# A change to a kernel

A Trainium2 kernel in raw Bass. Each change is traced through the code before it is run; then its result is given, and at the end why.

## The inputs

From the reference program:

~~~python
D_MODEL = 1024
BATCH = 1
SEQ = 256
DEPTH = 2
DEC_BATCH = 8
DEC_SEQ = 1
PAST_LEN = 256
PAGE_SIZE = 128
N_EVEN = (DEPTH + 1) // 2
N_ODD = DEPTH // 2
CONV_CH = D_MODEL // 2
CONV_W = 31
SB_HEADS = 8
SB_HEAD_DIM = 64
SB_WIDTH = SB_HEADS * SB_HEAD_DIM
EVEN_IN = 2 * CONV_CH + 3 * SB_WIDTH
EVEN_MIX = CONV_CH + SB_WIDTH
Q_BLOCK = 128
SB_BIAS_INIT = -6.0
RET_HEADS = 8
RET_DK = D_MODEL // RET_HEADS
RET_DV = 2 * RET_DK
RET_QK = RET_HEADS * RET_DK
RET_V = RET_HEADS * RET_DV
ODD_IN = 2 * RET_QK + 2 * RET_V
RET_CHUNK = 128
ROPE_BASE = 10000.0
D_FF = 2816
N_EXPERTS = 8
TOP_K = 2
D_FF_EXPERT = 3584
EPS = 1e-6
kernel_name = 'conv_stickbreak_retention_moe_decoder_step'
~~~

The reference program's inputs, by name, type and shape:

~~~text
x_prompt: float32 [1, 256, 1024]
x_sample: float32 [8, 1, 1024]
cache_sb_k: float32 [1, 20, 128, 8, 64]
cache_sb_v: float32 [1, 20, 128, 8, 64]
cache_conv: float32 [1, 8, 30, 512]
state_ret: float32 [1, 8, 8, 128, 256]
page_table: int32 [8, 2]
norm_mix_even: float32 [1, 1024]
w_in_even: float32 [1, 1024, 2560]
conv_w: float32 [1, 31, 512]
conv_b: float32 [1, 512]
conv_ln_g: float32 [1, 512]
conv_ln_b: float32 [1, 512]
sb_q_norm: float32 [1, 64]
sb_k_norm: float32 [1, 64]
sb_bias: float32 [1, 8]
w_out_even: float32 [1, 1024, 1024]
norm_ffn_even: float32 [1, 1024]
ffn_w_gate: float32 [1, 1024, 2816]
ffn_w_up: float32 [1, 1024, 2816]
ffn_w_down: float32 [1, 2816, 1024]
norm_mix_odd: float32 [1, 1024]
w_in_odd: float32 [1, 1024, 6144]
ret_gn_g: float32 [1, 2048]
ret_gn_b: float32 [1, 2048]
w_out_odd: float32 [1, 2048, 1024]
norm_ffn_odd: float32 [1, 1024]
router_w: float32 [1, 1024, 8]
moe_w_gate: float32 [1, 8, 1024, 3584]
moe_w_up: float32 [1, 8, 1024, 3584]
moe_w_down: float32 [1, 8, 3584, 1024]
~~~

## The kernel

This version passes the check below. Parts that the changes do not touch are left out, as marked.

~~~python
from contextlib import ExitStack
import concourse.bass as bass
from concourse import mybir
import numpy as np
F32 = mybir.dt.float32
F32R = mybir.dt.float32r
I32 = mybir.dt.int32
U32 = mybir.dt.uint32
ALU = mybir.AluOpType
ACT = mybir.ActivationFunctionType
AX = mybir.AxisListType
P = 128
D = 1024
DK = D // P
SEQ = 256
NS = 8
T = SEQ + NS
# ... lines 18 to 21 left out
W = 31
H = 8
# ... lines 24 to 30 left out
RV = 2048
EV = RV // H
# ... lines 33 to 36 left out
ZP = H * ZW
# ... lines 38 to 50 left out
CGT = -(-W // CG_N)
# ... lines 52 to 55 left out
CONST = {}
_at = 0
for _name, _n in [("ident", P), ("eps", 1), ("negtri", P), ("negones", P), ("below", P), ("ones", P), ("mean_d", P),
# ... lines 59 to 64 left out
PARAM = {}
# ... lines 66 to 79 left out
def build(nc, x_prompt, x_sample, cache_k, cache_v, cache_conv, state_ret, page_table, const, decay, param, gain_moe,
# ... lines 81 to 83 left out
    with ExitStack() as ctx:
# ... lines 85 to 97 left out
        SQ = sb("SQ", [P, DK, T])
        HT = SQ
# ... lines 100 to 108 left out
        PB = [ctx.enter_context(nc.psum_tensor(f"bank{i}", [P, 512], F32)) for i in range(8)]
        used = {}
        def region(stage, name, *shape, dt=F32, at=None):
            n = int(np.prod(shape))
            if at is None:
                at = used.get(stage, 0)
                used[stage] = at + -(-n // 8) * 8
            assert at + n <= ARENA, (stage, name, at + n)
            return nc.alloc_sbuf_tensor_at(f"{stage}_{name}", [P, *shape], dt, offset=arena_at + 4 * at)
        def full(ap):
            return ap.bitcast(F32)
        def const_(name, parts=P):
            at, n = CONST[name]
            return C[0:parts, at:at + n]
        def param_(name):
            at, n = PARAM[name]
            return R[:, at:at + n]
        ident = const_("ident")
# ... lines 127 to 132 left out
        QN_VT = region("even", "QN_VT", 2 * HP * T + NT * SBW, at=used["even"])
        QN = region("even", "QN", 2 * HP, T)
        VT = region("even", "VT", NT, SBW)
        U = region("even", "U", CT, W - 1 + SEQ)
        UF = region("even", "UF", CT, NS, W)
        CA = region("even", "CA", CT, T)
        KO = region("even", "KO", NT, SBW)
        XI = Z[:, 0:3072].rearrange("p (a b) -> p a b", b=D)
        S0 = region("even", "S0", 3, NT)
        CC = L[:, 0:1024].rearrange("p (a b) -> p a b", b=CH)
        FVE = L[:, 0:HP * T].rearrange("p (a b) -> p a b", b=T)
        SG = Z[:, 0:CT * T].rearrange("p (a b) -> p a b", b=T)
        SW = A[:, 0:CT * NS * W].rearrange("p (a b c) -> p a b c", b=NS, c=W)
        CD = QR[:, 0:CT, :]
        CQ = QR[:, CT:2 * CT, :]
        UO = KO[32:32 + W - 1, 2, :]
        US = KO[64:64 + NS, 2, :]
        SPREAD = KO[0:2 * H, 0:2, :].rearrange("p a b -> p (a b)")
        QS = RS[0:NS, :, :].rearrange("p a t -> p (a t)")[:, 0:SBW]
        KQ = A[:, 0:2 * SBW].rearrange("p (a b) -> p a b", b=SBW)
        XN = QN_VT[:, 0:3072].rearrange("p (a b) -> p a b", b=D)
        MIX = SQ
        LL = [L, nc.alloc_sbuf_tensor_at("even_L1", [P, ZP // 2 + ZS], F32, offset=rows_at)]
        DG = [x[:, at + i * CG_N * P:at + (i + 1) * CG_N * P].rearrange("p (w n) -> p w n", n=P)
              for x, at in ((A, 1056), (QR[:, :, :].rearrange("p n t -> p (n t)"), 0)) for i in range(2)]
        flat = "p a b -> p (a b)"
        LATE = [x[:, :, :].rearrange(flat)[:, i * SBW:(i + 1) * SBW]
                for x, n in ((QN, 4), (U, 2), (CA, 2)) for i in range(n)]
        HDH = region("ffn", "HDH", FT, T, dt=F32R)
        HDL = region("ffn", "HDL", FT, T, dt=F32R)
        HF = region("ffn", "HF", 2, T)
        GA = region("ffn", "GA", 2, T)
        QT = region("odd", "QT", H, T)
        KT = region("odd", "KT", H, T)
        VR = region("odd", "VR", 2, RV)
        YH = region("odd", "YH", 2 * H, T, dt=F32R)
        YL = region("odd", "YL", 2 * H, T, dt=F32R)
        DT = region("odd", "DT", H, 2 * P)
        R1 = region("odd", "R1", 2, T)
        R2 = region("odd", "R2", 2, T)
        SC = region("odd", "SC", 2, ZW)
        KD = region("odd", "KD", 2, 2 * P)
        RP = region("odd", "RP", 2, EV)
        KM = region("odd", "KM", NS * P, dt=F32R)
        OS = region("odd", "OS", H, 2 * NS)
        SB = NS * EV
        at_y = 2 * H * T + 2 * RV
        at_r = at_y + 2 * 2 * H * T + H * 2 * P
        at_sc = at_r + 4 * T
        at_km = at_sc + 2 * ZW + 2 * 2 * P + 2 * EV
        assert used["odd"] == at_km + NS * P + 2 * H * NS and 3 * T <= NS * P
        assert 4 * T + 2 * EV <= at_km - at_sc and at_r - H * 2 * P - 2 * SB >= FT * T * 2 + 4 * T
        ST = [region("odd", f"ST{i}", SB, at=at)
              for i, at in enumerate((at_r - H * 2 * P - 2 * SB, at_r - H * 2 * P - SB, at_y, at_y + SB))]
        GS = region("odd", "GS", 4, T, at=at_r)
        KS = region("odd", "KS", D, dt=F32R, at=at_r)
# ... lines 189 to 194 stand in the diff
        used["moe"] = 2 * H * T + 2 * RV
        assert (MRING - RING) * CW <= used["moe"]
        HX = region("moe", "HX", NT, D)
        XG = region("moe", "XG", D)
        XEH = region("moe", "XEH", DK, P, dt=F32R)
        XEL = region("moe", "XEL", DK, P, dt=F32R)
        SI = region("moe", "SI", 2, FW)
        AC = region("moe", "AC", 2, FW)
        ATH = region("moe", "ATH", 2, FW, dt=F32R)
        ATL = region("moe", "ATL", 2, FW, dt=F32R)
        YE = region("moe", "YE", D)
        LG = region("moe", "LG", NT, E)
        MX = region("moe", "MX", NT, 8)
        MIF = region("moe", "MIF", NT, 8)
        GE = region("moe", "GE", NT, 8)
        S2 = region("moe", "S2", 2, NT, E)
        SE = region("moe", "SE", NT, E)
        DE = region("moe", "DE", NT, E)
        DS = region("moe", "DS", 2 * NT, E)
        DF = region("moe", "DF", 2 * NT)
        DX = region("moe", "DX", 2 * NT, dt=U32)
        SS = region("moe", "SS", 2, NT)
        SM = region("moe", "SM", 3, NT)
        TI = region("moe", "TI", 8, E)
        LT = region("moe", "LT", E, E)
        M1 = region("moe", "M1", TI_N, E)
        M2 = region("moe", "M2", TI_N, E)
        LF = region("moe", "LF", T)
        EI = region("moe", "EI", TI_N + 2)
        YO = region("moe", "YO", NT, D, at=2 * H * T + 2 * RV)
        XR0 = region("moe", "XR0", D)
        OL = region("moe", "OL", NT, P)
        DL = region("moe", "DL", 24)
        DY = region("moe", "DY", 2 * NT, dt=U32)
        OM = AC[:, :, :].rearrange("p a n -> p (a n)")[:, 0:NT * P].rearrange("p (t n) -> p t n", n=P)
        GT = LF
        XR = [XR0, SQ[:, :, :].rearrange("p k t -> p (k t)")[:, D:2 * D], SPARE[3]]
        G3R = SQ[:, :, :].rearrange("p k t -> p (k t)")[:, 0:D]
        ZT = region("zero", "ZT", 512, at=at_km)
        XS = nc.dram_tensor("moe_rows_in", [TI_N * P, D], F32).ap()
        YS = nc.dram_tensor("moe_rows_out", [(MAXI + 1) * P, D], F32).ap()
        PAD = nc.dram_tensor("moe_pad", [MAXI, P], F32).ap()
        FILLS = [(XS, i) for i in range(TI_N)] + [(YS, i) for i in range(E - 1, MAXI + 1)]
        N_FILL = 16 * len(FILLS)
        s_x = sem("s_x"); s_x0 = sem("s_x0"); s_const = sem("s_const"); s_cc = sem("s_cc"); s_pt = sem("s_pt"); s_decay = sem("s_decay")
        s_ring = [sem(f"s_ring{i}") for i in range(MRING)]
        s_hi = sem("s_hi"); s_lo = sem("s_lo")
        s_kv = [sem(f"s_kv{i}") for i in range(4)]
        s_state = [sem(f"s_state{i}") for i in range(4)]
        s_turn = sem("s_turn"); s_xt = sem("s_xt"); s_sq = sem("s_sq"); s_ms = sem("s_ms"); s_rt = sem("s_rt")
        s_ht = sem("s_ht"); s_hh = sem("s_hh"); s_hl = sem("s_hl")
# ... lines 246 to 260 left out
        s_km = sem("s_km"); s_out = sem("s_out"); s_new = sem("s_new"); s_os = sem("s_os"); s_ose = sem("s_ose")
# ... lines 262 to 336 left out
        def _(sp):
# ... lines 338 to 356 left out
            sp.dma_start(XI[:, 1, :], x_prompt[0, P:SEQ, :]).then_inc(s_x, 16)
# ... lines 358 to 387 left out
            def load_expert(e, it):
                for c, (kind, f, half) in enumerate(ORDER):
# ... lines 390 to 397 left out
                    if isinstance(it, int) and c < MRING:
# ... lines 399 to 401 left out
                        elif n == RING:
# ... lines 403 to 434 left out
        def _(pool):
# ... lines 436 to 451 left out
            def spread_taps(g):
# ... lines 453 to 457 left out
                at = g // CGT * W + taps(g)[0]
                nc.gpsimd.tensor_tensor(diag(g)[:, 0:n, :],
                                        ident.rearrange("p (o n) -> p o n", o=1).to_broadcast([P, n, P]),
                                        cw[:, at:at + n].rearrange("p (w o) -> p w o", o=1).to_broadcast([P, n, P]),
# ... lines 462 to 464 left out
            pool.wait_ge(s_x0, 32)
            pool.wait_ge(s_x, 48)
            nc.gpsimd.tensor_copy(SPREAD.rearrange("p (n o) -> p n o", o=HD),
                                  ident[0:2 * H, 0:2 * H].rearrange("p (n o) -> p n o", o=1)
                                  .to_broadcast([2 * H, 2 * H, HD])).then_inc(s_zero, 1)
            pool.wait_ge(s_ht, 2)
            for g in range(6):
                spread_taps(g)
            for b in range(4, NS):
                pool.wait_ge(s_kq, b - 3)
                pages(b, cache_k)
            for g in range(6, 2 * CGT):
                spread_taps(g)
            pool.wait_ge(s_uo, 1)
            pool.dma_start(conv_prompt[0, 0], UO[:]).then_inc(s_done, 16)
            pool.wait_ge(s_uo, 2)
            pool.dma_start(conv_sample[0, :, W - 2, :], US[:]).then_inc(s_done, 16)
            pool.wait_ge(s_vev, NT)
            pool.dma_start(v_prompt[0, 0].rearrange("(a p) h d -> p a (h d)", p=P), VT[:, 0:2, :])\
                .then_inc(s_done, 16)
            pool.dma_start(v_sample[0].rearrange("b o h d -> (b o) (h d)"), VT[0:NS, 2, :]).then_inc(s_done, 16)
            pool.wait_ge(s_kto, NT)
            pool.dma_start(k_prompt[0, 0].rearrange("(a p) h d -> p a (h d)", p=P), KO[:, 0:2, :])\
                .then_inc(s_done, 16)
            pool.dma_start(k_sample[0].rearrange("b o h d -> (b o) (h d)"), KO[0:NS, 2, :]).then_inc(s_done, 16)
            pool.wait_ge(s_z, H)
            pool.wait_ge(s_qn, 2 * HP)
            for b in range(4, NS - 2):
                pages(b, cache_v)
            for b in range(4):
                pool.wait_ge(s_kq, b + 5)
                pages(b, cache_v)
            pool.wait_ge(s_cg, 2 * CGT)
            pool.wait_ge(s_ut, 1)
            pages(NS - 2, cache_v)
            pool.wait_ge(s_cd, 1)
            pages(NS - 1, cache_v)
            def state_in(h):
                pool.dma_start(ST[h % 4].rearrange("p (b e) -> p b e", e=EV),
                               state_ret[0, :, h].rearrange("b d e -> d b e")).then_inc(s_state[h % 4], 16)
            pool.wait_ge(s_done, 16 * 7)
            pool.wait_ge(s_hid, 1)
            nc.gpsimd.memset(ZT[:, :], 0.0).then_inc(s_zt, 1)
            state_in(0)
            state_in(1)
            pool.dma_start(DT[:], decay.rearrange("p (h n) -> p h n", n=2 * P)).then_inc(s_decay, 16)
            pool.wait_ge(s_down, 16)
            state_in(2)
            state_in(3)
            for h in range(H):
                pool.wait_ge(s_new, 4 * (h + 1))
                pool.dma_start(ret_sample[0, :, h].rearrange("b d e -> d b e"),
# ... lines 517 to 523 stand in the diff
                pool.dma_start(ret_prompt[0, 0, h], RP[:, h % 2, :]).then_inc(s_rpo[h % 2], 16)
            for i in range(2):
                pool.wait_ge(s_rpo[i], 16 * H // 2)
            pool.wait_ge(s_yl, 2 * H)
            pool.dma_start(G3R, gain_moe.to_broadcast([P, D])).then_inc(s_decay, 16)
            pool.wait_ge(s_yst, N_FILL)
            pool.wait_ge(s_dest, 1)
            for t in range(NT):
                pool.wait_ge(s_hx, 2 * (t + 1))
                for c in range(2):
                    pool.indirect_dma_start(XS, bass.IndirectOffsetOnAxis(ap=DX[0:TOK[t], c * NT + t:c * NT + t + 1],
                                                                          axis=0),
                                            HX[0:TOK[t], t, :], None).then_inc(s_rows, 16)
            pool.wait_ge(s_last, 1)
            pool.wait_ge(s_rows, 16 * 2 * NT)
            pool.wait_ge(s_yst, N_FILL + 16 * (MAXI - 1))
            for t in range(NT):
                for c, rows in enumerate((YO[0:TOK[t], t, :], SPARE[t][0:TOK[t], :])):
                    pool.indirect_dma_start(rows, None, YS,
                                            bass.IndirectOffsetOnAxis(ap=DY[0:TOK[t], c * NT + t:c * NT + t + 1],
                                                                      axis=0)).then_inc(s_gy[t], 16)
        @block.tensor
        def _(pe):
            mm = nc.tensor.matmul
            turn = nc.tensor.transpose
            def arrived(q):
                pe.wait_ge(s_lo, q + 1)
            def mm3(out, lh, ll, rh, rl, start, stop):
                mm(out, lh, rh, start=start, stop=False)
                mm(out, lh, rl, start=False, stop=False)
                return mm(out, ll, rh, start=False, stop=stop)
            def parts(q):
                return WH[:, q % WRING, :], WL[:, q % WRING, :]
            def sumsq(r):
                for k in range(DK):
                    if k % 2 == 0:
                        pe.wait_ge(s_sq, NT + 4 * (r - 1) + k // 2 + 1)
                    last = mm(PB[4][:, 0:T], const_("mean_d"), SQ[:, k, :], start=(k == 0), stop=(k == DK - 1))
                last.then_inc(s_ms, 1)
            def project(q, j, out, done, first=None, beside=None):
                wh, wl = (as_in(x) for x in parts(q))
                if j == 0:
                    arrived(q)
                cols = slice(j * P, (j + 1) * P)
                for k in range(DK):
                    if first is not None:
                        pe.wait_ge(s_hl, DK * first + k + 1)
                    last = mm3(out, wh[:, k, cols], wl[:, k, cols], HH[:, k, :], HL[:, k, :], k == 0, k == DK - 1)
                    if k == DK - 1:
                        last.then_inc(done, 1)
                    if beside is not None:
                        beside(k)
# ... lines 576 to 603 left out
            def turn_tokens(x, k):
                for t in range(NT):
                    last = turn(PB[4 + k % 4][:, t * P:t * P + TOK[t]],
                                x[0:TOK[t], t, k * P:(k + 1) * P], ident[0:TOK[t], 0:TOK[t]])
# ... lines 608 to 630 left out
            for c in range(CT):
                for b in range(2):
                    last = turn(PB[4 + c][:, b * 120:b * 120 + 120], CC[0:120, b, c * P:(c + 1) * P],
                                ident[0:120, 0:120])
# ... lines 635 to 645 left out
            for n in range(HP):
                pe.wait_ge(s_qks, n + 1)
                project(C_EVEN + 8 + n // 2, n % 2, PB[n][:, 0:T], s_vp)
                if n == 0:
                    pe.wait_ge(s_qks, 2 * HP)
                    for i in range(2 * HP):
                        last = mm(PB[6][0:2 * H, 0:T], heads[:, 2 * H - 2 - 2 * i:4 * H - 2 - 2 * i], SQ[:, i, :],
# ... lines 653 to 655 left out
            for t in range(NT):
                for j in range(HP):
                    last = turn(PB[t][0:TOK[t], j * P:(j + 1) * P], FVE[:, j, t * P:t * P + TOK[t]], ident)
                last.then_inc(s_vt, 1)
            pe.wait_ge(s_qks, 2 * HP)
            for c in range(CT):
                last = turn(PB[4][0:W - 1, c * P:(c + 1) * P], U[:, c, SEQ:SEQ + W - 1], ident)
            last.then_inc(s_ut, 1)
            for c in range(CT):
                last = turn(PB[5][0:NS, c * P:(c + 1) * P], UF[:, c, :, W - 1], ident)
            last.then_inc(s_ut, 1)
            def conv(g):
# ... lines 668 to 673 left out
                for i, w in enumerate(taps(g)):
                    last = mm(PB[4][:, c % 2 * SEQ:(c % 2 + 1) * SEQ], diag(g)[:, i, :], U[:, c, w:w + SEQ],
# ... lines 676 to 679 left out
            for n in range(2 * HP):
# ... lines 681 to 685 left out
                mm(PB[6 + n % 2][:, 0:T], SPREAD[:, n * P:(n + 1) * P], RS[0:2 * H, 1, :],
                   start=True, stop=True).then_inc(s_qms, 1)
            pe.wait_ge(s_qn, HP)
            for j in range(HP):
                last = turn(PB[3][0:NS, j * P:(j + 1) * P], QN[:, j, SEQ:T], ident)
            last.then_inc(s_qs, 1)
            pe.wait_ge(s_qn, 2 * HP)
            for t in range(NT):
                pe.wait_ge(s_vev, t + 1)
                for j in range(HP):
                    last = turn(PB[t][0:TOK[t], j * P:(j + 1) * P], QN[:, HP + j, t * P:t * P + TOK[t]], ident)
                last.then_inc(s_ktm, 1)
            def scores_even(h):
                if h < NT:
                    pe.wait_ge(s_kto, h + 1)
                elif h == NT:
# ... lines 702 to 706 left out
                mm(PB[h % 4][:, 0:SEQ], k[:, 0:P], q[:, 0:SEQ], start=True, stop=True)
                mm(PB[h % 4][:, SEQ:ZW], k[:, P:SEQ], q[:, P:SEQ], start=True, stop=True).then_inc(s_z, 1)
            def spread_q(b):
                if b >= 3:
                    pe.wait_ge(s_kq, b - 2)
                mm(PB[5 + b % 3][:, 0:SBW], C[0:NS, b:b + 1].to_broadcast([NS, P]), QS[:], start=True, stop=True)\
# ... lines 713 to 729 left out
            def suffix(h):
# ... lines 731 to 736 left out
                if h < H:
                    lk = Z[:, h * ZW:(h + 1) * ZW]
                    mm(PB[h % 4][:, 0:ZW], const_("negtri"), lk, start=True, stop=False)
                    mm(PB[h % 4][:, P:SEQ], const_("negones"), lk[:, SEQ:ZW], start=False, stop=True)\
                        .then_inc(s_suf, 1)
                else:
                    lk = Z[:, ZP:ZP + ZS]
                    mm(PB[h % 4][:, 0:ZS], const_("negtri"), lk, start=True, stop=False)
                    mm(PB[h % 4][:, 0:ZS // 2], const_("negones"), lk[:, ZS // 2:ZS], start=False, stop=True)\
# ... lines 746 to 753 left out
            def attend(h):
# ... lines 755 to 758 left out
                mm(out[:, 0:SEQ], VT[:, 0, h * HD:(h + 1) * HD], a[:, 0:SEQ], start=True, stop=False)
                mm(out[:, P:SEQ], VT[:, 1, h * HD:(h + 1) * HD], a[:, SEQ:ZW], start=False, stop=True)\
# ... lines 761 to 766 left out
            for c in range(CT):
                last = mm(PB[4][:, 0:T], const_("mean_ch"), CA[:, c, :], start=(c == 0), stop=(c == CT - 1))
# ... lines 769 to 771 left out
            for b in range(NS):
                if b == 2:
                    pe.wait_ge(s_cq, 1)
                    for c in range(CT):
                        last = mm(PB[2][:, 0:T], const_("mean_ch"), CQ[:, c, :], start=(c == 0), stop=(c == CT - 1))
                    last.then_inc(s_cv, 1)
                if b < 4:
                    pe.wait_ge(s_kv[b], 32 * 3)
            for b in range(NS):
                if b < 4:
                    pe.wait_ge(s_kv[b], 32 * 3)
                else:
                    pe.wait_ge(s_state[b - 4], 32)
                for hp in range(HP):
                    for g in range(PAGES):
                        at = ZP + (g * NS + b) * H + 2 * hp
                        last = mm(PB[0][:, (hp * NS + b) * 2:(hp * NS + b) * 2 + 2],
                                  (KV[:, b * PAGES + g, :] if b < 4 else LATE[(b - 4) * PAGES + g])
                                  [:, hp * P:(hp + 1) * P], A[:, at:at + 2],
                                  start=(g == 0), stop=(g == PAGES - 1))
                last.then_inc(s_avs, 1)
            pe.wait_ge(s_mixa, HP + 2)
            down(0, HH, HL, lambda k: pe.wait_ge(s_ml, k + 1))
            sumsq(1)
            project_first(C_FFN, (PB[0][:, 0:T], PB[1][:, 0:T]), s_gu, 1)
            for c in range(FF // IC):
                if c >= 2:
                    pe.wait_ge(s_hid, 2 * (c - 1))
                for g in range(1 if c == 0 else 0, 2):
                    for j in range(2):
                        project(C_FFN + 2 * c + g, j, PB[4 * (c % 2) + 2 * g + j][:, 0:T], s_gu)
            pe.wait_ge(s_hid, FT - 2)
            down(1, HDH, HDL, lambda k: pe.wait_ge(s_hdl, k + 1))
            sumsq(2)
            project_first(C_ODD, (PB[0][:, 0:T], PB[1][:, 0:T]), s_rq, 2)
            for n in range(2, 2 * H):
                if n >= 4:
                    pe.wait_ge(s_rot, n - 3)
                project(C_ODD + n // 2, n % 2, PB[n % 4][:, 0:T], s_rq)
            def turn_v(c):
                pe.wait_ge(s_rvf, 2 * c + 2)
                if c >= 1:
                    pe.wait_ge(s_rve, 2 * c)
                    pe.wait_ge(s_v3l, c)
                for t in range(NT):
                    for j in range(2):
                        out = PB[2 + t // 2][0:TOK[t], (t % 2) * IC + j * P:(t % 2) * IC + (j + 1) * P]
                        last = turn(out, FV[:, 2 * (c % 2) + j, t * P:t * P + TOK[t]], ident)
                    if t >= 1:
                        last.then_inc(s_rvt, 1)
            def outer(h, groups):
                pe.wait_ge(s_v3l, h + 1)
                pe.wait_ge(s_km, h + 1)
                for g in groups:
                    u = 4 * h + g
                    if u >= 3:
                        pe.wait_ge(s_new, u - 2)
                    for i in range(2):
                        b = 2 * g + i
# ... lines 831 to 849 stand in the diff
                elif n < 4:
                    pe.wait_ge(s_rve, 2 * H)
                    pe.wait_ge(s_v3l, H)
                elif n >= 6:
                    pe.wait_ge(s_gs, n - 1)
                project(C_ODD + 16 + n // 2, n % 2, gate_bank(n), s_g, beside=beside)
            for c in range(H + 3):
                if c < H:
                    for j in range(2):
                        n = 2 * c + j
                        if n < 2:
                            pe.wait_ge(s_rot, 2 * H - 3 + n)
                        else:
                            pe.wait_ge(s_rvf, n - 1)
                        project(C_ODD + 8 + c, j, PB[n % 2][:, 0:T], s_rv,
                                beside=samples_beside(c - 3) if c >= 3 and j == 1 else None)
                        if c >= 3 and j == 0:
                            outer(c - 3, (3,))
# ... lines 868 to 873 stand in the diff
                        last = turn(PB[4 + h // 4][0:NS, (h % 4) * P:(h % 4 + 1) * P], KT[:, h, SEQ:T], ident)
                    last.then_inc(s_ks, 1)
                if 1 <= c <= H:
                    turn_v(c - 1)
                if 2 <= c <= H + 1:
                    outer(c - 2, range(3))
# ... lines 880 to 886 stand in the diff
                else:
                    pe.wait_ge(s_sce, h - 1)
                    pe.wait_ge(s_kde, h - 1)
                    pe.wait_ge(s_rpe, h - 1)
                mm(PB[h % 2][:, 0:SEQ], KT[:, h, 0:P], QT[:, h, 0:SEQ], start=True, stop=True)
                mm(PB[h % 2][:, SEQ:ZW], KT[:, h, P:SEQ], QT[:, h, P:SEQ], start=True, stop=True).then_inc(s_sc, 1)
                for m in range(2):
                    last = turn(PB[2 + h % 2][:, m * P:(m + 1) * P], KT[:, h, m * P:(m + 1) * P], ident)
                last.then_inc(s_kt, 1)
            def values(h):
                pe.wait_ge(s_sce, h + 1)
                if h >= 1:
                    pe.wait_ge(s_oe, h)
                for j in range(2):
                    out = PB[4][:, j * SEQ:(j + 1) * SEQ]
                    v = VR[:, :, h * EV + j * P:h * EV + (j + 1) * P]
                    mm(out, v[:, 0, :], SC[:, h % 2, 0:SEQ], start=True, stop=False)
                    last = mm(out[:, P:SEQ], v[:, 1, :], SC[:, h % 2, SEQ:ZW], start=False, stop=True)
                last.then_inc(s_o, 1)
            def prompt_state(h):
                pe.wait_ge(s_kde, h + 1)
                for m in range(2):
                    last = mm(PB[2 + h % 2][:, EV:2 * EV], KD[:, h % 2, m * P:(m + 1) * P],
                              VR[:, m, h * EV:(h + 1) * EV], start=(m == 0), stop=(m == 1))
                last.then_inc(s_rp, 1)
            def mean(h):
                pe.wait_ge(s_oe, h + 1)
                if h >= 1:
                    pe.wait_ge(s_ort, h)
                for j in range(2):
                    last = mm(PB[5][:, 0:T], const_("mean_ev"), OD[:, h % 2, j, :], start=(j == 0), stop=(j == 1))
                last.then_inc(s_om, 1)
            def variance(h):
                pe.wait_ge(s_oq, h + 1)
                for j in range(2):
                    last = mm(PB[5][:, 0:T], const_("mean_ev"), OQ[:, h % 2, j, :], start=(j == 0), stop=(j == 1))
                last.then_inc(s_ov, 1)
            scores(0)
            for h in range(H):
                if h + 1 < H:
                    scores(h + 1)
                if h >= 1:
                    variance(h - 1)
                values(h)
                prompt_state(h)
                for n in gates_in(h):
                    gate_group(n)
                mean(h)
            def out_ready(k):
                if k == 2:
                    variance(H - 1)
                pe.wait_ge(s_yl, k + 1)
            pe.wait_ge(s_rpe, H)
            down(2, YH, YL, out_ready)
            def turn_rows(half):
                for t in range(NT):
                    for k in range(4):
                        last = turn(PB[4 * half + t][0:TOK[t], k * P:(k + 1) * P],
                                    XT[:, 4 * half + k, t * P:t * P + TOK[t]], ident)
                    last.then_inc(s_ht2, 1)
            def router(half):
                for k in range(4 * half, 4 * half + 4):
                    last = mm(PB[3][0:E, 0:T], RW[:, k * E:(k + 1) * E], XT[:, k, :], start=(k == 0), stop=(k == DK - 1))
# ... lines 950 to 959 left out
            for t in range(NT):
                last = turn(PB[7][0:TOK[t], P + t * E:P + (t + 1) * E], LF[0:E, t * P:t * P + TOK[t]],
                            ident[0:E, 0:E])
            last.then_inc(s_lg, 1)
            mm(PB[3][:, 0:P], const_("ones"), const_("below"), start=True, stop=True)
            pe.wait_ge(s_sel, 1)
            mm(PB[7][:, 0:NT * E], const_("below"), SE[:, :, :], start=True, stop=False)
            mm(PB[7][:, E:NT * E], const_("ones"), SE[:, 0:2, :], start=False, stop=False)
            mm(PB[7][:, 2 * E:NT * E], const_("ones"), SE[:, 0, :], start=False, stop=True)
            mm(PB[7][:, 32:32 + NT * E], const_("ones"), SE[:, :, :], start=True, stop=True).then_inc(s_lg, 1)
            pe.wait_ge(s_items, 1)
            n_items = pe.value_load(EII[0:1, TI_N:TI_N + 1], min_val=E, max_val=MAXI)
            def turn_in(it):
                pe.wait_ge(s_xl, it * 16 + 16)
                for k in range(DK):
                    last = turn(PB[k // 4][:, (k % 4) * P:(k % 4 + 1) * P], XG[:, k * P:(k + 1) * P], ident)
# ... lines 976 to 978 left out
            for t in range(NT):
                last = turn(PB[7][:, t * P:t * P + TOK[t]], OL[0:TOK[t], t, :], ident[0:TOK[t], 0:TOK[t]])
            last.then_inc(s_turn, 1)
            turn_in(0)
            with pe.Fori(0, n_items) as it:
# ... lines 984 to 999 left out
                def turn_hidden(f):
                    pe.wait_ge(s_ac, it * MSTEPS + f + 1)
                    for j in range(4):
                        last = turn(PB[6][:, j * P:(j + 1) * P], AC[:, f % 2, j * P:(j + 1) * P], ident)
# ... lines 1004 to 1037 left out
            for half in range(2):
                pe.wait_ge(s_yee, n_items * 2 + (1 + half))
                for t in range(NT):
                    mm(PB[back_bank(half, t)][0:TOK[t], :], GT[:, t * P:t * P + TOK[t]],
                       YE[:, half * 512:(half + 1) * 512], start=True, stop=True).then_inc(s_turn, 1)
        @block.scalar
        def _(act):
            func = nc.scalar.activation
            high = [0]
            def prepare(q):
                q = min(q, C_MOE - 1)
                for n in range(high[0], q + 1):
# ... lines 1050 to 1052 left out
                    func(WH[:, n % WRING, 0:size(n)], chunk(n)[:, 0:size(n)], ACT.Copy).then_inc(s_hi, 1)
                high[0] = max(high[0], q + 1)
            def norm_act(r, q):
                func(RS[:, 0, 0:1], eps, ACT.Sqrt).then_inc(s_ach, 1)
                for i in range(4):
# ... lines 1058 to 1060 left out
                    func(SQ[:, 2 * i:2 * i + 2, :], XT[:, 2 * i:2 * i + 2, :], ACT.Square).then_inc(s_sq, 1)
# ... lines 1062 to 1064 left out
                for k in range(DK):
                    act.wait_ge(s_ht, NT + DK * (r - 1) + k + 1)
                    func(HH[:, k, :], HT[:, k, :], ACT.Copy).then_inc(s_hh, 1)
# ... lines 1068 to 1073 left out
            for t in range(NT):
                rows = slice(0, TOK[t])
                came(act, t)
                func(SQ[:, :, :].rearrange("p k t -> p (k t)")[rows, 0:D], XI[rows, t, :], ACT.Square,
# ... lines 1078 to 1083 left out
            for k in range(DK):
                act.wait_ge(s_turn, k + 1)
                func(HH[:, k, :], PB[4 + k % 4][:, 0:T], ACT.Copy, scale=g0[:, k:k + 1]).then_inc(s_hh, 1)
            prepare(C_EVEN + 2)
            for c in range(CT):
                act.wait_ge(s_turn, 2 * DK + c + 1)
                func(UF[:, c, :, 0:W - 1], PB[4 + c][:, 0:NS * (W - 1)].rearrange("p (b w) -> p b w", w=W - 1),
                     ACT.Copy).then_inc(s_win, 1)
# ... lines 1092 to 1099 left out
            for n in range(2 * HP):
                act.wait_ge(s_qk, n + 1)
                func(QR[:, n, :], PB[n][:, 0:T], ACT.Copy)
                func(SQ[:, n, :], PB[n][:, 0:T], ACT.Square).then_inc(s_qks, 1)
                if n % 2:
                    prepare(C_EVEN + 7 + n // 2)
            for n in range(HP):
                act.wait_ge(s_vp, n + 1)
                func(FVE[:, n, :], PB[n][:, 0:T], ACT.Copy).then_inc(s_vfe, 1)
# ... lines 1109 to 1113 left out
            for t in range(NT):
                act.wait_ge(s_vt, t + 1)
                func(VT[0:TOK[t], t, :], PB[t][0:TOK[t], :], ACT.Copy).then_inc(s_vev, 1)
            act.wait_ge(s_ut, 1)
            func(UO[:], PB[4][0:W - 1, :], ACT.Copy).then_inc(s_uo, 1)
            act.wait_ge(s_ut, 2)
            func(US[:], PB[5][0:NS, :], ACT.Copy).then_inc(s_uo, 1)
            act.wait_ge(s_qs, 1)
            func(QS[:], PB[3][0:NS, :], ACT.Copy).then_inc(s_qse, 1)
            for t in range(NT):
                act.wait_ge(s_ktm, t + 1)
                func(KO[0:TOK[t], t, :], PB[t][0:TOK[t], :], ACT.Copy).then_inc(s_kto, 1)
# ... lines 1126 to 1150 left out
            log_keep(1)
            weights(0)
            weights(1)
            act.wait_ge(s_cg, 2 * CGT)
            for c in range(2):
                func(CA[:, c, 0:SEQ], PB[4][:, c * SEQ:(c + 1) * SEQ], ACT.Identity,
                     bias=param_("conv_b")[:, c:c + 1]).then_inc(s_conv, 1)
            act.wait_ge(s_cd, 1)
            func(CQ, CD, ACT.Square).then_inc(s_cq, 1)
            act.wait_ge(s_cv, 1)
            func(RS[:, 0, :], PB[2][:, 0:T], ACT.Sqrt, bias=eps).then_inc(s_crt, 1)
            ln_b = param_("ln_b")
            for c in range(CT):
                act.wait_ge(s_cn, c + 1)
                func(MIX[:, c, :], CD[:, c, :], ACT.Silu, bias=ln_b[:, c:c + 1]).then_inc(s_mixc, 1)
            act.wait_ge(s_mixc, CT)
            for k in range(DK):
                if k == CT:
                    act.wait_ge(s_mixa, HP + 2)
                func(HH[:, k, :], MIX[:, k, :], ACT.Copy).then_inc(s_mh, 1)
            down_act(0)
            norm_act(1, C_FFN + 2)
            for c in range(FF // IC):
                for j in range(2):
                    i = 2 * c + j
                    act.wait_ge(s_gu, 4 * c + j + 1)
                    if i >= 2:
                        act.wait_ge(s_hid, i - 1)
                    func(GA[:, j, :], PB[4 * (c % 2) + j][:, 0:T], ACT.Silu).then_inc(s_silu, 1)
                prepare(C_FFN + 2 * c + 3)
                for j in range(2):
                    act.wait_ge(s_hid, 2 * c + j + 1)
                    func(HDH[:, 2 * c + j, :], HF[:, j, :], ACT.Copy).then_inc(s_hdh, 1)
                prepare(C_FFN + 2 * c + 4)
            down_act(1)
            norm_act(2, C_ODD + 2)
            for c in range(H):
                prepare(C_ODD + c + 3)
            act.wait_ge(s_done, 16 * 7)
            def copy_v(c):
                act.wait_ge(s_rvt, 2 * c + 1)
                func(VR[:, :, c * IC:(c + 1) * IC], PB[2][:, :].rearrange("p (t n) -> p t n", n=IC), ACT.Copy)\
                    .then_inc(s_rve, 1)
                act.wait_ge(s_rvt, 2 * c + 2)
                if c >= 2:
                    act.wait_ge(s_out, 4 * (c - 1))
                func(V3[0:NS, c % 2, :], PB[3][0:NS, 0:IC], ACT.Copy)
                func(V3[64:64 + NS, c % 2, :], PB[3][0:NS, 0:IC], ACT.Copy).then_inc(s_rve, 1)
            def gate(n):
                act.wait_ge(s_g, n + 1)
                if n == 0:
                    act.wait_ge(s_km, H)
# ... lines 1203 to 1214 stand in the diff
                    for i in range(2):
                        func(KS[0:NS, i * 512:(i + 1) * 512], PB[4 + i][0:NS, :], ACT.Copy)
                        func(KS[32:32 + NS, i * 512:(i + 1) * 512], PB[4 + i][0:NS, :], ACT.Copy).then_inc(s_kse, 1)
                if 1 <= c <= H:
                    copy_v(c - 1)
                if c < H:
                    prepare(C_ODD + 8 + c + 3)
                if c == H + 1:
                    gate(0)
                    gate(1)
# ... lines 1225 to 1234 stand in the diff
                if h >= 2:
                    act.wait_ge(s_rp, h - 1)
                for m in range(2):
                    last = func(KD[:, h % 2, m * P:(m + 1) * P], PB[2 + h % 2][:, m * P:(m + 1) * P], ACT.Copy,
                                scale=kdecay[:, 2 * h + m:2 * h + m + 1])
                last.then_inc(s_kde, 1)
            def outputs(h):
                act.wait_ge(s_o, h + 1)
                if h >= 2:
                    act.wait_ge(s_yl, 2 * (h - 1))
                func(OD[:, h % 2, :, SEQ:T], OS[:, h, :].rearrange("p (j b) -> p j b", b=NS), ACT.Copy)
                func(OD[:, h % 2, :, 0:SEQ], PB[4][:, :].rearrange("p (j n) -> p j n", n=SEQ), ACT.Copy)\
                    .then_inc(s_oe, 1)
            def squares(h):
                act.wait_ge(s_od, h + 1)
                if h >= 2:
                    act.wait_ge(s_ov, h - 1)
                func(OQ[:, h % 2], OD[:, h % 2], ACT.Square).then_inc(s_oq, 1)
            def root(h):
                act.wait_ge(s_ov, h + 1)
                if h >= 2:
                    act.wait_ge(s_on, 2 * (h - 1))
                func(RS[:, h % 2, :], PB[5][:, 0:T], ACT.Sqrt, bias=eps).then_inc(s_ort, 1)
            def gated_high(h):
                if h == 0:
                    for i in range(4):
                        act.wait_ge(s_sto[i], 16 * H // 4)
                for n in (2 * h, 2 * h + 1):
                    act.wait_ge(s_y, n + 1)
                    func(YH[:, n, :], OD[:, h % 2, n % 2, :], ACT.Copy).then_inc(s_yh, 1)
            gate(3)
            decayed_keys(0)
            for h in range(H):
                if h >= 1:
                    squares(h - 1)
                if h + 1 < H:
                    decayed_keys(h + 1)
                if h >= 1:
                    root(h - 1)
                outputs(h)
                if h != 6:
                    prepare(min(C_ODD + 20 + h, C_OUTO + 2))
                for i, n in enumerate(gates_in(h)):
                    if i == 1 and h >= 1:
                        gated_high(h - 1)
                    gate(n)
                if h >= 5:
                    gated_high(h - 1)
            squares(H - 1)
            root(H - 1)
            prepare(C_OUTO + 3)
            gated_high(H - 1)
            down_act(2)
            def high_moe(it, c):
# ... lines 1289 to 1294 left out
                elif isinstance(it, int):
# ... lines 1296 to 1299 left out
                func(WH[:, q % WRING, :], chunk(q), ACT.Copy).then_inc(s_hi, 1)
# ... lines 1301 to 1312 left out
            for i in range(2 * NT):
                half, t = i // NT, i % NT
                func(XR[t][0:TOK[t], half * 512:(half + 1) * 512], PB[4 * half + t][0:TOK[t], :], ACT.Copy)\
# ... lines 1316 to 1323 left out
            def copy_in(it):
                act.wait_ge(s_xtp, it + 1)
                for i in range(2):
                    func(XEH[:, 4 * i:4 * i + 4, :], PB[i][:, :].rearrange("p (k n) -> p k n", n=P), ACT.Copy)\
                        .then_inc(s_xeh, 1)
            copy_in(0)
            with act.Fori(0, n_items) as it:
                def turned(f):
# ... lines 1332 to 1334 left out
                    func(ATH[:, f % 2, :], PB[6][:, :], ACT.Copy).then_inc(s_ate, 1)
# ... lines 1336 to 1355 left out
                for i in range(2):
                    func(YE[:, i * 512:(i + 1) * 512], PB[4 + i][:, :], ACT.Copy).then_inc(s_yee, 1)
        @block.vector
        def _(dve):
# ... lines 1360 to 1420 left out
            for c in range(CT):
                dve.wait_ge(s_sig, c + 1)
                bank = PB[4 * (c // 2) + c % 2]
                V.tensor_tensor(U[:, c, W - 1:W - 1 + SEQ], bank[:, 0:SEQ], SG[:, c, 0:SEQ], ALU.mult)
                V.tensor_tensor(UF[:, c, :, W - 1], bank[:, SEQ:T], SG[:, c, SEQ:T], ALU.mult).then_inc(s_u, 1)
# ... lines 1426 to 1433 left out
            for w in range(W):
                for c in (2, 3):
                    u = U[:, c, w:w + SEQ]
                    if w == 0:
                        V.tensor_scalar(CA[:, c, 0:SEQ], u, cw[:, c, w:w + 1], cb[:, c:c + 1], ALU.mult, ALU.add)\
                            .then_inc(s_dch, 1)
                    else:
                        dve.wait_ge(s_dch, before + 2 * (w - 1) + c - 1)
                        V.scalar_tensor_tensor(out=CA[:, c, 0:SEQ], in0=u, scalar=cw[:, c, w:w + 1],
                                               in1=CA[:, c, 0:SEQ], op0=ALU.mult, op1=ALU.add).then_inc(s_dch, 1)
# ... lines 1444 to 1452 left out
            link(V.tensor_reduce(CA[:, :, SEQ:T], SW[:], AX.X, ALU.add))
            for c in range(CT):
                last = V.tensor_scalar(CA[:, c, SEQ:T], CA[:, c, SEQ:T], cb[:, c:c + 1], None, ALU.add)
# ... lines 1456 to 1504 left out
            for hp in range(HP):
                dve.wait_ge(s_av, 2 * hp + 2)
                V.tensor_copy(MIX[:, CT + hp, 0:SEQ], PB[av_bank(hp)][:, 0:SEQ]).then_inc(s_mixa, 1)
            dve.wait_ge(s_avs, NS)
            avs = PB[0][:, 0:HP * NS * 2].rearrange("p (a b i) -> p a b i", b=NS, i=2)
            for i in range(2):
                V.tensor_copy(MIX[i * HD:(i + 1) * HD, CT:CT + HP, SEQ:T], avs[i * HD:(i + 1) * HD, :, :, i])\
# ... lines 1512 to 1541 left out
            for n in range(2 * H):
# ... lines 1543 to 1550 left out
                V.tensor_tensor((QT, KT)[g][:, h, :], R1[:, n % 2, :], R2[:, n % 2, :], ALU.add).then_inc(s_rot, 1)
# ... lines 1552 to 1565 left out
            for c in range(H + 2):
# ... lines 1567 to 1580 left out
                if c >= 2:
                    h = c - 2
                    dve.wait_ge(s_state[h % 4], 32 + 16 * (h // 4 + 1))
                    for g in range(4):
                        u = 4 * h + g
                        dve.wait_ge(s_out, u + 1)
                        s = ST[h % 4][:, g * 512:(g + 1) * 512]
                        V.scalar_tensor_tensor(out=s, in0=s, scalar=GAMMA[h], in1=PB[4 + u % 3][:, :],
                                               op0=ALU.mult, op1=ALU.add).then_inc(s_new, 1)
# ... lines 1590 to 1594 left out
            def decayed_scores(h):
# ... lines 1596 to 1598 left out
                V.tensor_tensor(SC[:, h % 2, 0:SEQ], PB[h % 2][:, 0:SEQ], DT[:, h, :], ALU.mult)
                V.tensor_tensor(SC[:, h % 2, SEQ:ZW], PB[h % 2][:, SEQ:ZW], DT[:, h, 0:P], ALU.mult)\
                    .then_inc(s_sce, 1)
            def new_state(h):
# ... lines 1603 to 1605 left out
                V.tensor_copy(RP[:, h % 2, :], PB[2 + h % 2][:, EV:2 * EV]).then_inc(s_rpe, 1)
# ... lines 1607 to 1802 left out
def tables():
    C = np.zeros((P, NCONST), np.float32)
    p = np.arange(P)
    def put(name, a):
        at, n = CONST[name]
        C[:, at:at + n] = np.broadcast_to(np.asarray(a, np.float64), (P, n))
    put("ident", np.eye(P))
# ... lines 1810 to 1818 left out
    put("mean_ev", 1.0 / EV)
    half = P // 2
    inv = np.float32(10000.0) ** (-np.linspace(0.0, 1.0, half, dtype=np.float32))
    pos = np.concatenate([np.arange(SEQ), np.full(NS, PAST)]).astype(np.float32)
# ... lines 1823 to 1828 left out
    put("kdecay", np.stack([gamma[h] ** (SEQ - 1 - (m * P + p)) for h in range(H) for m in range(2)], axis=1))
# ... lines 1830 to 1837 left out
    key, query = np.meshgrid(np.arange(SEQ), np.arange(SEQ), indexing="ij")
# ... lines 1839 to 1844 left out
_OUTS = [(1, SEQ, D), (NS, 1, D), (1, 1, SEQ, H, HD), (1, 1, SEQ, H, HD), (1, NS, 1, H, HD), (1, NS, 1, H, HD),
         (1, 1, W - 1, CH), (1, NS, W - 1, CH), (1, 1, H, P, EV), (1, NS, H, P, EV)]
# ... lines 1847 to 1879 left out
~~~

## The check

Each version is built for the chip and then run in the instruction-level simulator with its race detector on. The run must end, and the outputs must be finite and agree with the reference within bounds. A version can fail by a data race, a semaphore race, a deadlock, NaN or inf, wrong values, a read of memory that it has not written, or a refusal by the build. The simulator fills memory that was never written with NaN and refuses most reads of bytes that still belong to an earlier tile. The race detector takes semaphore waits and drains, with what follows from them, as order. Queue order serves between TensorE's matmuls and transposes, except in the row-tile case below; on another engine it does not order a compute instruction's write after an earlier compute instruction's read, whatever the distance. It also counts as data races, when nothing orders them, two engines on one PSUM bank and 32-partition quadrant, reads included; two matmuls from different row tiles of one tiling mode into one bank and quadrant; and two Pool instructions in which different Q7 cores both read or both write the same 16 partitions, the cores being counted from each operand's start partition. A wait on an engine's compute instruction covers its earlier compute instructions. Most reads of SBUF or PSUM bytes last written under another tensor's name are refused, padding included.

## Change 1, to the kernel above

~~~diff
--- before.py
+++ after.py
@@ -189,6 +189,7 @@
         GS2 = region("odd", "GS2", 3, T, at=at_km)
         FV = region("odd", "FV", 4, T, at=at_sc)
         V3 = region("odd", "V3", 2, EV, dt=F32R, at=at_sc + 4 * T)
+        OR = SQ[:, 4:8, :].rearrange("p k t -> p (k t)")[:, 0:4 * EV].rearrange("p (h n) -> p h n", h=2)
         OD = SQ[:, 0:4, :].rearrange("p (u a) t -> p u a t", u=2)
         OQ = SQ[:, 4:8, :].rearrange("p (u a) t -> p u a t", u=2)
         MORE = region("moe", "MORE", MRING - RING, CW)
@@ -517,7 +518,7 @@
                                ST[h % 4].rearrange("p (b e) -> p b e", e=EV)).then_inc(s_sto[h % 4], 16)
                 if h + 4 < H:
                     pool.wait_ge(s_sto[h % 4], 16)
-                    pool.wait_ge(s_os, h + 1)
+                    pool.wait_ge(s_os, 2 * h + 1)
                     state_in(h + 4)
             for h in range(H):
                 pool.wait_ge(s_rpe, h + 1)
@@ -831,19 +832,23 @@
                         last = mm(PB[4 + u % 3][:, i * EV:(i + 1) * EV], KM[0:96, b * P:(b + 1) * P],
                                   V3[0:96, h % 2, :], start=True, stop=True)
                     last.then_inc(s_out, 1)
-            def sample_outputs(h, first, n):
-                if first == 0:
-                    pe.wait_ge(s_new, 4 * (h + 1))
-                    if h >= 1:
-                        pe.wait_ge(s_ose, h)
-                for i in range(first, first + n):
-                    j, b = i // NS, i % NS
-                    last = mm(PB[7][:, i:i + 1], ST[h % 4][:, b * EV + j * P:b * EV + (j + 1) * P],
-                              QT[:, h, SEQ + b:SEQ + b + 1], start=True, stop=True)
-                if first + n == 2 * NS:
-                    last.then_inc(s_os, 1)
+            def sample_rows(h):
+                pe.wait_ge(s_new, 4 * (h + 1))
+                if h >= 1:
+                    pe.wait_ge(s_ose, 2 * h)
+                for r in range(2):
+                    for i in range(4):
+                        at = SEQ + 4 * r + i
+                        last = mm(PB[7][32 * i:32 * i + 32, r * EV:(r + 1) * EV], QT[:, h, at - 31:at + 1],
+                                  ST[h % 4][:, (4 * r + i) * EV:(4 * r + i + 1) * EV], start=True, stop=True)
+                last.then_inc(s_os, 1)
+            def sample_turn(h):
+                pe.wait_ge(s_ose, 2 * h + 1)
+                for n in range(4):
+                    last = turn(PB[7][:, n * P:(n + 1) * P], OR[:, h % 2, n * P:(n + 1) * P], ident)
+                last.then_inc(s_os, 1)
             def samples_beside(h):
-                return lambda k: sample_outputs(h, 4 * (k - 4), 4) if k >= 4 else None
+                return lambda k: sample_rows(h) if k == 4 else None
             def gate_group(n, beside=None):
                 if n < 2:
                     pe.wait_ge(s_rvf, 2 * H - 1 + n)
@@ -868,6 +873,8 @@
                 else:
                     outer(c - 3, (3,))
                     gate_group(min(2 * (c - H), 3), samples_beside(c - 3))
+                if c >= 3:
+                    sample_turn(c - 3)
                 if c == 0:
                     pe.wait_ge(s_rot, 2 * H)
                     for h in range(H):
@@ -880,7 +887,7 @@
                 if c == H:
                     gate_group(1)
             pe.wait_ge(s_rve, 2 * H)
-            pe.wait_ge(s_ose, H)
+            pe.wait_ge(s_ose, 2 * H)
             def scores(h):
                 if h < 2:
                     pe.wait_ge(s_gs, h + 3)
@@ -1203,12 +1210,24 @@
                 if n >= 7:
                     act.wait_ge(s_y, n - 6)
                 func(gate_tile(n), gate_bank(n), ACT.Silu).then_inc(s_gs, 1)
+            def rows_out_of(h):
+                act.wait_ge(s_os, 2 * h + 1)
+                func(OR[:, h % 2, :], PB[7][:, :], ACT.Copy).then_inc(s_ose, 1)
+            def columns_of(h):
+                act.wait_ge(s_os, 2 * h + 2)
+                func(OS[:, h, :].rearrange("p (j r i) -> p j r i", j=2, r=2),
+                     PB[7][:, :].rearrange("p (r j i w) -> p j r i w", r=2, j=2, i=4)[:, :, :, :, 31], ACT.Copy)\
+                    .then_inc(s_ose, 1)
             for c in range(H + 3):
                 if c < H:
                     for j in range(2):
                         n = 2 * c + j
                         act.wait_ge(s_rv, n + 1)
                         func(FV[:, n % 4, :], PB[n % 2][:, 0:T], ACT.Copy).then_inc(s_rvf, 1)
+                        if c >= 3 and j == 0:
+                            rows_out_of(c - 3)
+                    if c >= 3:
+                        columns_of(c - 3)
                 if c == 0:
                     act.wait_ge(s_zero, 5)
                     act.wait_ge(s_ks, 1)
@@ -1225,10 +1244,9 @@
                     prepare(C_ODD + 19)
                 elif c == H + 2:
                     gate(2)
-                if c >= 3:
-                    h = c - 3
-                    act.wait_ge(s_os, h + 1)
-                    func(OS[:, h, :], PB[7][:, 0:2 * NS], ACT.Copy).then_inc(s_ose, 1)
+                if c >= H:
+                    rows_out_of(c - 3)
+                    columns_of(c - 3)
             kdecay = const_("kdecay")
             def decayed_keys(h):
                 act.wait_ge(s_kt, h + 1)
~~~

### Trace

1. The hunks, in order.
 - Hunk 1 adds `OR`, a view of SQ slices 4 to 7: 4*264 = 1056 words, of which 1024 are taken as [P, 2, 512].
 - Hunk 2: the Pool wait before `state_in(h + 4)` moves from `s_os` h+1 to 2h+1.
 - Hunk 3: `sample_outputs` becomes `sample_rows` (8 matmuls into PB[7], one `s_os`) and `sample_turn` (4 transposes into PB[7], one `s_os`). `samples_beside` fires once, at k == 4.
 - Hunk 4: PE calls `sample_turn(c - 3)` for c >= 3, ahead of the `c == 0` block and ahead of `turn_v`.
 - Hunk 5: the PE wait after the loop becomes `s_ose` 2H.
 - Hunk 6: ACT gains `rows_out_of` and `columns_of`. For 3 <= c < H they sit in the FV part of the iteration.
 - Hunk 7: for c >= H both are called at the end of the ACT iteration.

2. Are the matmul operands in bounds and legal? `QT[:, h, at - 31:at + 1]` with r=0, i=0 has at=256 and gives columns 225..256. With r=1, i=3, at=263 and the columns are 232..263, the last of T=264. Stationary width is 32, and the moving operand is 256 words of `ST`. Output starts at partition 0, 32, 64 or 96 and takes columns 0..255 or 256..511 of one bank. The eight outputs cover all 128 partitions and 512 columns, so `rows_out_of` finds no unwritten word. The r=1 matmul clears written-bits of its quadrant, not data, as the Trainium skill's PSUM page states; nothing accumulates, so this closes.

3. Do the values land correctly? Sample b = 4r+i is the last of its 32 stationary columns, so it goes to partition 32i+31, columns r*256 + j*128 + p. Transpose n = 2r+j puts it at PB[7] partition p, column n*128 + 32i + 31. `columns_of` reads "(r j i w)" with w = 31 and writes "(j r i)", which is j*8 + b. That matches the layout read by `outputs`.

4. Does `OR` collide with another use of SQ? The first write follows `s_os` 1, which PE raises after the odd projections consumed `s_hl` for the normalised rows. A rewrite of `OR[:, h % 2]` at h+2 follows `columns_of(h)`, which waited for the transposes to finish reading. `OQ` is written by `squares` later on the same ACT queue, after the same waits. The name is SQ throughout, so no foreign bytes are read.

5. Is PB[7] ordered? `sample_rows(h)` waits `s_ose` 2h, i.e. `columns_of(h-1)`. `rows_out_of(h)` waits `s_os` 2h+1. `sample_turn(h)` waits `s_ose` 2h+1, and `columns_of(h)` waits `s_os` 2h+2. The chain alternates strictly. For h=0 the bank and quadrants are those the old matmuls already used. The definition of `gate_bank` is left out.

6. Pool: `s_os` 2h+1 comes from the last matmul reading `ST[h % 4]`. The transposes do not read ST, so refilling it then is ordered.

7. Can the queues progress at c = 3? PE: project j=0, `outer(0,(3,))`, project j=1 with `sample_rows(0)` at k=4, then `sample_turn(0)` waiting `s_ose` 1. ACT: FV for n=6, then `rows_out_of(0)` waiting `s_os` 1. Before that increment PE needs `s_rvf` 6 (n=7), given by ACT at c=2, and `s_new` 4 from DVE, fed by `s_out` 4. ACT then raises `s_ose` to 1, copies FV n=7, and `columns_of(0)` waits `s_os` 2. PE reaches the transposes with `s_ose` 1 and raises it. Afterwards PE runs `turn_v(2)` (needs `s_rvf` 6) and ACT runs `copy_v(2)`. No cycle.

8. Does c = 7 behave alike? h = 4: `rows_out_of(4)` sits in the FV part and makes `s_ose` 9; `columns_of(4)` makes it 10. PE then does `turn_v(6)`, after which `s_rvt` = 14, and ACT's `copy_v(6)` waits 13 and 14. This trip also completes.

9. What happens at c = 8 = H, where hunk 7's placement applies? PE takes the else branch: `outer(5,(3,))`, then `gate_group(0, ...)` with `sample_rows(5)`, which waits `s_ose` 10 (met) and raises `s_os` to 11. It then calls `sample_turn(5)`, whose first line is `pe.wait_ge(s_ose, 2 * h + 1)`, a wait for 11. Only after that in program order comes `if 1 <= c <= H: turn_v(c - 1)`, i.e. `turn_v(7)`.

10. Who raises `s_ose` to 11? Only `rows_out_of(5)` on ACT. In ACT's iteration 8, `c < H` is false, so the FV part is skipped. The next call is `if 1 <= c <= H: copy_v(c - 1)`, i.e. `copy_v(7)`, which opens with `act.wait_ge(s_rvt, 2 * c + 1)`: 15. `rows_out_of(5)` stands after it, under `if c >= H`. `s_rvt` stands at 14 after `turn_v(6)`; 15 comes from `turn_v(7)`, which sits behind PE's wait for `s_ose` 11. PE waits on ACT and ACT waits on PE.

11. Could another increment break the cycle? `s_rvt` is raised for t = 1 and 2 of each `turn_v`, two per call and seven calls so far: 14 exactly. `s_ose` has two per head for heads 0 to 4: 10 exactly. Each wait sits in its engine's own instruction stream, and a later instruction there cannot supply the missing count. The Trainium skill's page on hangs names unsatisfiable semaphore waits as a usual cause. In the old code PE had no wait on `s_ose` between `sample_outputs(5)` and `turn_v(7)`, so ACT's late copy was harmless.

12. Weighing: bounds, values, the `s_os`/`s_ose` chain on PB[7] and the reuse of SQ close in the printed lines. The cycle at c = 8 does not depend on timing and is reached on every schedule. The forecast is a hang with PE at `s_ose` >= 11 and ACT at `s_rvt` >= 15.

Verdict before the run: it deadlocks (chance of passing: 3 in 100).

### Result

The version deadlocked.

~~~text
DeadlockException: Deadlock detected!
simulate(): machine quiescent with 15 timeline(s) still parked — deadlock:
  Core 0: PE waits for ACT, ACT waits for PE.
  The program has branches, so an instruction said to be still to come may never run.
  Core 0: PE is stuck at I-5242 (Matmult, kernel.py:848): s_ose (Sem206) is 10 and must be >= 11. ACT I-7727 (Activation, kernel.py:1215) would add 1, but comes 4 instructions after I-7721, where ACT is stuck; 5 more instructions would add to it.
  Core 0: ACT is stuck at I-7721 (Activation, kernel.py:1199): s_rvt (Sem188) is 14 and must be >= 15. PE I-5252 (Matmult, kernel.py:820) would add 1, but comes 8 instructions after I-5242, where PE is stuck; 1 more instruction would add to it.
  Core 0: PL is stuck at I-1294 (DMACopy, kernel.py:517): s_new (Sem204) is 24 and must be >= 28. DVE I-9228 (TensorScalarPtr, kernel.py:1606) would add 1, but comes 2 instr
~~~

## Trying a fix

Steps 9 and 10 found it: PE's `s_ose` is 10 and must reach 11; ACT's `s_rvt` is 14 and must reach 15. Running `turn_v(c - 1)` before `sample_turn(c - 3)` breaks the cycle and leaves ACT's order alone; c = 9 and 10 have no `turn_v`.

~~~diff
--- before.py
+++ after.py
@@ -874,6 +874,4 @@
                     outer(c - 3, (3,))
                     gate_group(min(2 * (c - H), 3), samples_beside(c - 3))
-                if c >= 3:
-                    sample_turn(c - 3)
                 if c == 0:
                     pe.wait_ge(s_rot, 2 * H)
@@ -883,4 +881,6 @@
                 if 1 <= c <= H:
                     turn_v(c - 1)
+                if c >= 3:
+                    sample_turn(c - 3)
                 if 2 <= c <= H + 1:
                     outer(c - 2, range(3))
~~~

At c = 8, `turn_v(7)` lifts `s_rvt` to 16, ACT finishes `copy_v(7)` and `rows_out_of(5)` makes `s_ose` 11. For c = 3 to 7, `turn_v` needs only earlier `copy_v` calls, so ACT waiting in `columns_of` does not block it. Counts and space stay equal. At c = 9, `gate(0)` precedes `rows_out_of(6)` and waits `s_km` 8, likely following `s_out` 28, already issued. Values for heads 5 to 7 remain unproved, a small risk. Chance of passing: 88 in 100.

The patched version passed the check.

The pass confirms that running `turn_v(c - 1)` first cures the cycle; no wait is added, and on a chip it was not run. The move also puts heads 0 to 4's transposes behind `turn_v`, though their iterations had no cycle. The forecast's "needs only earlier `copy_v` calls" is too narrow: `turn_v` also has "pe.wait_ge(s_rvf, 2 * c + 2)", met by ACT's FV copies up to the iteration before, and "pe.wait_ge(s_v3l, c)", whose increments are in left-out lines. Its `s_km` remark guesses at left-out lines.

## Why change 1 failed

The deciding rule is in the message: an engine's stream cannot pass an unmet wait, and here each wait's increment lies behind the other engine's wait. Before the change PE had no `s_ose` wait between head 5's matmuls and `turn_v(7)`, so a late copy on ACT was harmless. A chip would hang too (not run); the Trainium skill's page on debugging hangs lists unsatisfiable waits as a cause.

The trace in hindsight. The forecast of a deadlock was right. Steps 9 to 11 decided it: their two waits and both counts are the message's.

Step 5 left PB[7]'s other users open because `gate_bank` is not printed. Since the patched version passed with the same matmuls, transposes and PB[7] reads, the checker found no fault in the layout, the QT window, the SQ reuse or that bank. That is a simulator result and does not settle the chip. The trace named no second fault, and the runs showed none.

To carry over. When a one-way handoff between two engines becomes a round trip inside a software-pipelined loop, walk each kind of iteration, above all the one where the loop's branches change, and check that no engine's reply stands behind a wait whose increment the other engine issues only after waiting for that reply. A reply may stand behind another wait on the same engine: in the patched version `rows_out_of(5)` still follows `copy_v(7)`, whose increments PE now issues first.
